# A change to a kernel

A Trainium2 kernel in raw Bass. Each change is traced through the code before it is run; then its result is given, and at the end why.

## The inputs

From the reference program:

~~~python
D_MODEL = 1024
BATCH = 1
SEQ = 512
DEPTH = 2
N_MIXERS = 2
HEAD_DIM = 128
N_MAIN_HEADS = 12
N_MEM_HEADS = 4
N_MEM = 256
INNER = (N_MAIN_HEADS + N_MEM_HEADS) * HEAD_DIM
MAIN_W = N_MAIN_HEADS * HEAD_DIM
MEM_W = N_MEM_HEADS * HEAD_DIM
RET_KEY_DIM = HEAD_DIM // 2
BLOCK_Q = 128
RET_CHUNK = 128
ROPE_BASE = 10000.0
EPS = 1e-6
NEG = -1e30
FOX_IN = 3 * MAIN_W + N_MAIN_HEADS + MEM_W + INNER
RET_IN = 2 * N_MAIN_HEADS * RET_KEY_DIM + MAIN_W + MEM_W + INNER
N_FOX = len(range(0, DEPTH, N_MIXERS))
N_RET = len(range(1, DEPTH, N_MIXERS))
DEPTH_2 = 1
GRID_W = 64
CTX_LEN = 256
D_HYENA = 512
D_GLA = D_MODEL - D_HYENA
GLA_HEADS = 4
GLA_DK = D_GLA // 2
GLA_DV = D_GLA
GLA_HEAD_DK = GLA_DK // GLA_HEADS
GLA_HEAD_DV = GLA_DV // GLA_HEADS
GATE_RANK = 16
GATE_NORMALIZER = 16.0
GLA_CHUNK = 64
SHORT_CONV = 3
FILTER_EMB = 33
FILTER_BANDS = (FILTER_EMB - 1) // 2
FILTER_HIDDEN = 64
FAST_DECAY_PCT = 0.3
SLOW_DECAY_PCT = 1.5
DECAY_TARGET = 1e-2
D_FF = 4 * D_MODEL
def setup_inputs(seed=0):
    out = dict(first_inputs(seed))
    for name, value in second_inputs(seed + 1).items():
        if name != "x":
            out[name + "_2"] = value
    return out
def setup_inputs(seed=0):
    import zlib
    import numpy as np
    out = dict(_drawn_inputs(seed))
    spreads = {}
    factors = {'mem_norm_g': 8.0,
     'ctx_2': 3.322,
     'c_ctx_2': 4.573,
     'conv_b_2': 4.389,
     'gk_w_fwd_2': 3.048,
     'gk_b_fwd_2': 8.0,
     'gk_w_bwd_2': 4.036,
     'gk_b_bwd_2': 8.0,
     'gla_norm_2': 8.0,
     'norm_mlp_2': 3.795}
    for name, (base, spread) in spreads.items():
        noise = np.random.default_rng([zlib.crc32(name.encode()), seed]).standard_normal(out[name].shape)
        drawn = base * np.exp(spread * noise) if base else spread * noise
        out[name] = __import__('jax').numpy.asarray(drawn.astype(out[name].dtype))
    for name, factor in factors.items():
        out[name] = (out[name] * factor).astype(out[name].dtype)
    return out
~~~

## The kernel

This version passes the check below. Parts that the changes do not touch are left out, as marked.

~~~python
import math
from contextlib import ExitStack
import numpy as np
import concourse.bass as bass
from concourse import mybir
ALU = mybir.AluOpType
ACT = mybir.ActivationFunctionType
AX = mybir.AxisListType
F32 = mybir.dt.float32
F32R = mybir.dt.float32r
BF16 = mybir.dt.bfloat16
U32 = mybir.dt.uint32
KB = 1024
BASE = 16640
NRAW, NW = 5, 3
T = 512
MAGIC = 12582912.0
TWO_PI_HI = 6.28125
TWO_PI_LO = 2.0 * math.pi - 6.28125
PI_BELOW = 3.1415925
PAR = {}
_at = 0
# ... lines 23 to 27 left out
NPAR = _at
class Count:
    def __init__(self, sem):
        self.sem, self.n = sem, 0
class Line:
    def __init__(self, count):
        self.count, self.work, self.seen = count, [], {}
    def wait(self, *marks):
        for c, v in marks:
            if self.seen.get(c, 0) < v:
                self.seen[c] = v
                self.work.append((None, c.sem, v))
    def quiet(self, f, *a, after=(), **k):
        self.wait(*after)
        self.work.append((f, a, k, None, 0))
    def do(self, f, *a, after=(), **k):
        self.wait(*after)
        self.count.n += 1
        self.work.append((f, a, k, self.count.sem, 1))
        return (self.count, self.count.n)
    def dma(self, f, dst, src, count, after=()):
        self.wait(*after)
        count.n += 16
        self.work.append((f, (dst, src), {}, count.sem, 16))
        return (count, count.n)
    def replay(self, eng):
        for w in self.work:
            if w[0] is None:
                eng.wait_ge(w[1], w[2])
            else:
                i = w[0](*w[1], **w[2])
                if w[3] is not None:
                    i.then_inc(w[3], w[4])
# ... lines 61 to 63 left out
    def __init__(self, ap):
        self.ap, self.free = ap, ()
def weight_plan():
    plan = []
    def pair(w, k0, k1, cols):
        for k in range(k0, k1, 4):
            plan.append(("w", w, k, cols))
    def ada(i):
        plan.append(("ada", i // 8, i % 8, None))
    left = list(range(47, -1, -1))
    for i in range(8):
        pair("kv%d" % (i // 4), 0, 8, (256 * (i % 4),))
    plan.append(("f", "fox", 0, None))
    for cols in [4620, 5132 + 1536, 4876, 5132 + 1792]:
        pair("fox", 0, 8, (cols,))
        ada(left.pop())
        ada(left.pop())
    for p in range(6):
        for cols in (1536 + 256 * p, 256 * p, 3072 + 256 * p, 5132 + 256 * p):
            pair("fox", 0, 8, (cols,))
            ada(left.pop())
            if p < 2:
                ada(left.pop())
    for n in range(4):
        for k in (12, 0, 4, 8):
            pair("out0", k, k + 4, (256 * n,))
            if left:
                ada(left.pop())
    for cols in [3072, 3584 + 1536, 3328, 3584 + 1792]:
        pair("ret", 0, 8, (cols,))
    for p in range(6):
        for cols in ((128 * p, 768 + 128 * p), (1536 + 256 * p,), (3584 + 256 * p,)):
            pair("ret", 0, 8, cols)
    for n in range(4):
        for k in (12, 0, 4, 8):
            pair("out1", k, k + 4, (256 * n,))
    for cols in (512, 1024, 768, 1280, 0, 256, 2560, 1536):
        pair("in2", 0, 8, (cols,))
    plan.append(("g", "in2", 0, None))
    for cols in (1792, 2048, 2304, 2816):
        pair("in2", 0, 8, (cols,))
    for n in range(4):
        pair("out2", 0, 8, (256 * n,))
    def up(g):
        for n in range(4):
            pair("up", 0, 8, (1024 * g + 256 * n,))
    def down(g):
        for n in range(4):
            pair("down", 8 * g, 8 * g + 8, (256 * n,))
    up(0)
    for g in range(1, 4):
        up(g)
        down(g - 1)
    down(3)
    return plan
def program(nc, a, out):
    with ExitStack() as stack:
        build(nc, a, out, stack)
def build(nc, a, out, stack):
    V, S, G, PE, SP = nc.vector, nc.scalar, nc.gpsimd, nc.tensor, nc.sync
    sems = []
    def count(name):
        c = Count(stack.enter_context(nc.semaphore(name)))
        sems.append(c)
        return c
    def at(name, shape, kb, dt=F32, extra=0):
        return nc.alloc_sbuf_tensor_at(name, shape, dt, offset=BASE + int(kb * KB) + extra)
    pe, dve, act, pool, sp = (Line(count("s_" + n)) for n in ("pe", "dve", "act", "pool", "sp"))
# ... lines 132 to 136 left out
    s_c = [count("s_c%d" % i) for i in range(12)]
    s_out = count("s_out")
    psum = stack.enter_context(nc.psum_tensor("banks", [128, 8, 512], F32))
# ... lines 140 to 142 left out
    X = at("X", [128, 8, T], 44)
    HH = at("HH", [128, 8, T], 60, F32R)
    HL = at("HL", [128, 8, T], 76, F32R)
    OH = at("OH", [128, 16, T], 92, F32R)
    OL = at("OL", [128, 16, T], 124, F32R)
# ... lines 148 to 161 left out
    eps, mod, modc = small["eps"], small["mod"], small["modc"]
    def P(name, i=0, n=1):
        o = PAR[name][0] + i
        return par[:, o:o + n]
    def copy(dst, src, after=()):
        return act.do(S.activation, dst, src, ACT.Copy, after=after)
    def copy_scaled(dst, src, scale, after=()):
        return act.do(S.activation, dst, src, ACT.Copy, scale=scale, after=after)
    def afn(dst, src, f, after=(), **k):
        return act.do(S.activation, dst, src, f, after=after, **k)
    def tt(dst, x, y, op, after=()):
        return dve.do(V.tensor_tensor, dst, x, y, op, after=after)
    def ts(dst, x, s1, s2, op0, op1=None, after=()):
        if op1 is None:
            return dve.do(V.tensor_scalar, dst, x, s1, None, op0, after=after)
        return dve.do(V.tensor_scalar, dst, x, s1, s2, op0, op1, after=after)
    def stt(dst, x, s, y, op0, op1, after=()):
        return dve.do(V.scalar_tensor_tensor, out=dst, in0=x, scalar=s, in1=y, op0=op0, op1=op1, after=after)
    def vcopy(dst, src, after=()):
        return dve.do(V.tensor_copy, dst, src, after=after)
    def mm(dst, w, x, start, stop, after=(), mark=False):
        f = pe.do if mark else pe.quiet
        return f(PE.matmul, dst, w, x, start=start, stop=stop, skip_group_check=True, after=after)
    def tr(dst, x, after=(), mark=False):
        f = pe.do if mark else pe.quiet
        return f(PE.transpose, dst, x, ident[:, :], after=after)
    bank = [Bank(psum[:, i, :]) for i in range(8)]
    lot = [0]
    def halves(t, h_dst, l_dst, after, bias=None):
        if bias is None:
            m = copy(h_dst, t, after=after)
            lot[0] += 1
            if lot[0] % 3:
                return pool.do(G.tensor_tensor, l_dst, t, h_dst.bitcast(F32), ALU.subtract, after=[m, *after])
            return tt(l_dst, t, h_dst.bitcast(F32), ALU.subtract, after=[m, *after])
        m = afn(h_dst, t, ACT.Identity, bias=bias, after=after)
        return stt(l_dst, t, bias, h_dst.bitcast(F32), ALU.add, ALU.subtract, after=[m, *after])
    plan = weight_plan()
    raw_free = [[] for _ in range(NRAW)]
    w_free = [[] for _ in range(NW)]
    landed, ready = {}, {}
    st = {"split": 0, "raw": 0, "take": 0, "nsplit": 0}
    later = []
    ada_acc = [at("ada0", [128, 1024], 140), at("ada1", [128, 1024], 144), at("ada2", [128, 1024], 201.5)]
    ada_mark, ada_free = [None, None, None], [[], [], []]
    silu_c = []
    def load_raw():
        i = st["raw"]
        if i >= len(plan):
            return
        st["raw"] += 1
        s = i % NRAW
        landed[i] = sp.dma(SP.dma_start, raw[:, s, :], a["wst"][i], s_raw[s], after=raw_free[s])
    def ada_reduce(which, dst, bias):
        def go():
            m = ada_mark[which]
            b = [bank[6], bank[7]]
            for h in range(2):
                for j in range(4):
                    k = tr(b[h].ap[:, 128 * j:128 * j + 128], ada_acc[which][:, 512 * h + 128 * j:512 * h + 128 * j + 128],
                           after=[m, *b[h].free], mark=(j == 3))
                r = dve.do(V.tensor_reduce, dst[:, 4 * h:4 * h + 4],
                           b[h].ap.rearrange("p (j q) -> p j q", j=4), AX.X, ALU.add, after=[k])
                b[h].free = [r]
            ada_free[which] = [k]
            ada_done.append(tt(dst, dst, bias, ALU.add, after=[r]))
# ... lines 228 to 260 left out
        m1 = copy(wh[:, q, :], raw[:, s, :], after=[m, *w_free[q]])
# ... lines 262 to 266 left out
    def take():
        u = st["take"]
        st["take"] += 1
        while st["nsplit"] <= u + 2 and split_next():
            pass
        while later and later[0][0] <= u:
            later.pop(0)[1]()
        return u % NW, ready[u]
    def release(q, m):
        w_free[q] = [m]
    def features(xh, xl, kts, n, first, last, after, banks, slot=None):
        q, m = slot or take()
        w = [wh[:, q, :].rearrange("p (k n) -> p k n", k=4), wl[:, q, :].rearrange("p (k n) -> p k n", k=4)]
# ... lines 280 to 291 left out
        if slot is None:
            release(q, e)
    def tokens(xh, xl, nt_tok, kh, after, banks, slot=None):
        q, m = slot or take()
        w = [wh[:, q, :].rearrange("p (k n) -> p k n", k=4), wl[:, q, :].rearrange("p (k n) -> p k n", k=4)]
# ... lines 297 to 308 left out
        return q, m, e
    def unit_f(xh, xl, n=T, after=(), banks=None):
        banks = banks or bank[0:2]
        for kh in range(2):
            features(xh, xl, range(4 * kh, 4 * kh + 4), n, kh == 0, kh == 1, after, banks)
    def unit_t(xh, xl, n=4, after=(), banks=None):
        banks = banks or bank[0:2]
        for kh in range(2):
            q, m, e = tokens(xh, xl, n, kh, after, banks)
            release(q, e)
    def take_128():
        q, m = take()
        w = [wh[:, q, :].rearrange("p (k n) -> p k n", k=8), wl[:, q, :].rearrange("p (k n) -> p k n", k=8)]
        return q, m, w
    def slot_128(q, m, w, xh, xl, n, after, b):
        for k in range(8):
            mm(b.ap[:, 0:n], w[0][:, k, :], xh[:, k, 0:n], k == 0, False, after=[m, after[k] if after else m, *b.free])
            mm(b.ap[:, 0:n], w[0][:, k, :], xl[:, k, 0:n], False, False)
            e = mm(b.ap[:, 0:n], w[1][:, k, :], xh[:, k, 0:n], False, k == 7, mark=(k == 7))
        b.done = e
        return e
    C0 = 167.5
    T1, T2 = at("T1", [128, T], C0 + 30), at("T2", [128, T], C0 + 32)
    R = at("R", [128, T], C0 + 38)
    ACC = at("ACC", [128, T], C0 + 24)
    ACC2 = at("ACC2", [128, T], C0 + 22)
    one = eps[:, 1:2]
    M = {}
    tfree = [[], []]
    turn = [0]
    def temp():
        turn[0] += 1
        i = turn[0] % 2
        return i, (T1, T2)[i], tfree[i]
    def add_square(t, n, first, after, acc=None, scale=1.0, name="acc"):
        acc = acc or ACC
        i, q, tf = temp()
        m = afn(q[:, 0:n], t, ACT.Square, after=[*after, *tf], scale=scale)
        if first:
            m = vcopy(acc[:, 0:n], q[:, 0:n], after=[m, *M.get(name + " free", [])])
        else:
            m = tt(acc[:, 0:n], acc[:, 0:n], q[:, 0:n], ALU.add, after=[m, M[name]])
        tfree[i] = [m]
        M[name] = m
    def rstd(src, after, n, dim, dst, dst_free, b):
        e = mm(b.ap[:, 0:n], ones[:, :], src, True, True, after=[*after, *b.free, M["cst"]], mark=True)
        m = afn(dst, b.ap[:, 0:n], ACT.Ln, after=[e, M["eps"], *dst_free], scale=1.0 / dim, bias=eps[:, 0:1])
        b.free = [m]
        return e, afn(dst, dst, ACT.Exp, after=[m], scale=-0.5)
    def acc_rstd(n, free=()):
        e, m = rstd(ACC[:, 0:n], [M["acc"]], n, 1024, R[:, 0:n], [*M.get("R free", []), *free], bank[6])
        M["acc free"] = [e]
        return m
    def normed(src, g, rm, n, xh, xl, after, bias=None, ks=range(8)):
        ms = []
        for k in ks:
            i, t, tf = temp()
            m = stt(t[:, 0:n], src[:, k, 0:n], g(k), R[:, 0:n], ALU.mult, ALU.mult, after=[rm, *tf, *after])
            h = halves(t[:, 0:n], xh[:, k, 0:n], xl[:, k, 0:n], [m, *after], None if bias is None else bias(k))
            tfree[i] = [h]
            ms.append(h)
        if ms:
            M["R free"] = [m]
        return Tiles(ms)
    MX = at("MX", [128, 8, 256], 148)
    MH, ML = at("MH", [128, 8, 256], 124, F32R), at("ML", [128, 8, 256], 132, F32R)
    maskf = at("maskf", [128, 128], 183.5)
    RM = at("RM", [128, 256], C0 + 8)
    m_par = sp.dma(SP.dma_start, par[:, :], a["par"], s_par)
    load_raw()
    m_mem = [sp.dma(SP.dma_start, MX[:, 4 * i:4 * i + 4, :], a["memT"][:, 4 * i:4 * i + 4, :], s_mem[i])
             for i in range(2)]
    load_raw()
    m_cst = sp.dma(SP.dma_start, ident[:, :], a["cst"][:, 0:128], s_c[0])
    m_cst = sp.dma(SP.dma_start, ones[:, :], a["cst"][:, 128:256], s_c[0])
    m_cst = sp.dma(SP.dma_start, maskf[:, :], a["cst"][:, 256:384], s_c[0])
    M["cst"], M["par"] = m_cst, m_par
    load_raw()
    m_x = sp.dma(SP.dma_start, X[:, :, :], a["xT"], s_x)
    for _ in range(NRAW - 3):
        load_raw()
    m = dve.do(V.memset, eps[:, 0:1], 1e-6)
    M["eps"] = dve.do(V.memset, one, 1.0)
    mem_h = Tiles()
    for k in range(8):
        m = copy_scaled(MH[:, k, :], MX[:, k, :], P("gm", k), [m_mem[k // 4], m_par])
        mem_h.append(stt(ML[:, k, :], MX[:, k, :], P("gm", k), MH[:, k, :].bitcast(F32), ALU.mult, ALU.subtract,
                         after=[m]))
        if k == 3:
            split_next()
    for k in range(8):
        add_square(MX[:, k, :], 256, k == 0, [m_mem[k // 4]])
    rcol = small["tq"]
    def mem_rstd():
        e, m = rstd(ACC[:, 0:256], [M["acc"]], 256, 1024, RM[:, :], [], bank[6])
        for t in range(2):
            e = mm(bank[7].ap[:, t:t + 1], ACC[:, 128 * t:128 * t + 128], ones[:, 0:1], t == 0, t == 1,
                   after=[*bank[7].free], mark=(t == 1))
        m2 = afn(rcol[:, 0:2], bank[7].ap[:, 0:2], ACT.Ln, after=[e], scale=1.0 / 1024, bias=eps[:, 0:1])
        bank[7].free = [m2]
        M["acc free"] = [e]
        return m, afn(rcol[:, 0:2], rcol[:, 0:2], ACT.Exp, after=[m2], scale=-0.5)
# ... lines 411 to 442 left out
    OFF = {0: 0, 1: T, 3: 896, 2: 1024}
    BK = {0: 2, 1: 3, 3: 3, 2: 4}
# ... lines 445 to 447 left out
    CB, CT = at("CB", [128, T], C0 + 26), at("CT", [128, T], C0 + 28)
    QSCALE = 1.0 / math.sqrt(128.0)
    mx, nmx, sm, rs = small["mx"], small["nmx"], small["sum"], small["rs"]
    def region(j):
        o = 0 if j != 3 else 384
        return bank[BK[j]], bank[BK[j]].ap[:, o:o + T - 128 * j]
    def gate_in(j, after, dst):
        i, t, tf = temp()
        m = afn(t[:, :], bank[j].ap, ACT.Tanh, after=[bank[j].done, *tf], scale=0.5)
        m = stt(dst, t[:, :], 1.0, bank[j].ap, ALU.add, ALU.mult, after=[m, *after])
        tfree[i] = [m]
        bank[j].free = [m]
        return m
    def store_v(after):
        es = []
        for t in range(2):
            dst, src = Vt[:, 2 * t:2 * t + 2, :], bank[t].ap.rearrange("p (t n) -> p t n", t=2)
            f = copy if t == 0 else vcopy
            es.append(f(dst, src, after=[bank[t].done, *after]))
            bank[t].free = [es[-1]]
        M["v"] = es
    def attend(h, v, b):
        for j in range(4):
            o = OFF[j]
            n = T - 128 * j
            e = mm(b.ap[:, 128 * j:T], v(j), PT[:, o:o + n], j == 0, j == 3,
                   after=[M["pt", j], *M["v"], *b.free], mark=(j == 3))
        M["o", h] = M["pt read"] = e
        M["v read"] = e
    def finish(tile, gate, gm, e, b):
        i, t, tf = temp()
        m = stt(t[:, :], b.ap, 0.5, gate, ALU.mult, ALU.mult, after=[e, *gm, *tf])
        b.free = [m]
        h = halves(t[:, :], OH[:, tile, :], OL[:, tile, :], [m])
        tfree[i] = [h]
        M["oh", tile] = h
        M["z read"] = m
# ... lines 485 to 507 left out
    def mem_turn(h):
        S4 = Sm.rearrange("p (i m) -> p i m", i=4)
        for j in range(2):
            b = bank[(4, 7)[j]]
            for i in range(4):
                e = tr(b.ap[:, 128 * i:128 * i + 128], S4[:, i, 128 * j:128 * j + 128],
                       after=[M["s"], *b.free], mark=(i == 3))
            M["pt", j] = (copy, vcopy)[j](PT[:, T * j:T * j + T], b.ap, after=[e, *M.get("pt readers", [])])
            b.free = [M["pt", j]]
        M["s read"] = [e]
    def mem_attend(l, h):
        b = bank[5]
        for j in range(2):
            e = mm(b.ap, vm[l][:, j, 128 * h:128 * h + 128], PT[:, T * j:T * j + T], j == 0, j == 1,
                   after=[M["pt", j], *b.free], mark=(j == 1))
        M["pt readers"] = [e]
        finish(12 + h, Zt[:, h % 2, :], [M["z", h % 2]], e, b)
    def project_out(l, steps):
        for n in range(4):
# ... lines 527 to 531 left out
            for j in range(2):
# ... lines 533 to 537 left out
                if l == 1:
                    add_square(X[:, t, :], T, t == 0, [m, *M["pt readers"]], ACC2, P("gf", t), "acc2")
    def store_q(j, scale, after):
        b = bank[j]
        M["q", j] = afn(Qt[:, j, :], b.ap, ACT.Copy, after=[b.done, *after], scale=scale)
        b.free = [M["q", j]]
# ... lines 544 to 572 left out
    bank[0].free = [m2]
# ... lines 574 to 586 left out
    bank[6].free = [M["cq"]]
# ... lines 588 to 594 left out
        bank[7].free = [cb]
# ... lines 596 to 604 left out
        free = {2: [], 3: [], 4: []}
# ... lines 606 to 624 left out
    BK_Q = {3: 2, 2: 3, 0: 3, 1: 4}
    OFF_Q = {3: 0, 2: 0, 0: 384, 1: 0}
    OFF_S = {3: 0, 2: T, 0: 896, 1: 1024}
# ... lines 628 to 641 left out
    def main_attend(h, b):
        attend(h, lambda j: Vt[:, j, 128 * (h % 2):128 * (h % 2) + 128], b)
        M["pt readers"] = [M["pt read"]]
    def fox_attend(h):
        main_attend(h, bank[5])
        finish(h, Zt[:, h % 2, :], [M["z", h % 2]], M["o", h], bank[5])
# ... lines 648 to 674 left out
    M["R free"] = [M["v read"], *M["R free"]]
    def next_h(g, bias=None, extra=()):
        rm = acc_rstd(T)
        return normed(X, g, rm, T, HH, HL, [M["x", 7], M["pe"], *extra], bias)
    M["pe"] = bank[1].done
    hs = next_h(lambda k: P("g1", k))
    QA, QB, KR = at("QA", [128, T], C0), at("QB", [128, T], C0 + 2), at("KR", [128, T], C0 + 4)
    QX, KX = at("QX", [128, T], C0 + 6), at("KX", [128, T], C0 + 16)
    QS, KS_ = at("QS", [128, T], C0 + 18), at("KSw", [128, T], C0 + 26)
    DT = [at("D%d" % i, [128, T], C0 + 34 + 2 * i) for i in range(2)]
    SQ = at("SQ", [128, T], C0 + 28)
    COS, SIN = at("COS", [128, T], 144), at("SIN", [128, T], 146)
# ... lines 687 to 690 left out
    def load_d(h):
        if h < 12:
            M["d"][h] = sp.dma(SP.dma_start, DT[h % 2][:, :], a["dec"][h], s_d[h % 2], after=d_free[h % 2])
# ... lines 694 to 704 left out
        bank[0].free, bank[1].free = [mq], [mk]
# ... lines 706 to 711 left out
        i, t, tf = temp()
        m1 = tt(t[:, :], QX[:, :], COS[:, :], ALU.mult, after=[mq, m_cos, *tf])
# ... lines 714 to 716 left out
        tfree[i] = [M["q"]]
        M["qx free"] = [M["q"]]
        i, t, tf = temp()
        m1 = tt(t[:, :], KX[:, :], COS[:, :], ALU.mult, after=[mk, *tf])
        m2 = tt(KS_[:, :], KS_[:, :], SIN[:, :], ALU.mult, after=[sk])
        M["k"] = tt(KR[:, :], t[:, :], KS_[:, :], ALU.add, after=[m1, m2])
        tfree[i] = [M["k"]]
# ... lines 724 to 742 left out
    def ret_attend(h):
        b = bank[(5, 7)[h % 2]]
        main_attend(h, b)
        M["sq"] = afn(SQ[:, :], b.ap, ACT.Square, after=[M["o", h], *M.get("sq free", [M["pe"]])])
    def ret_norm(h):
        e, m = rstd(SQ[:, :], [M["sq"]], T, 128, R[:, :], M["R free"], bank[6])
        M["sq free"] = [e]
        m = tt(R[:, :], R[:, :], Zt[:, h % 2, :], ALU.mult, after=[m, M["z", h % 2]])
        finish(h, R[:, :], [m], m, bank[(5, 7)[h % 2]])
        M["R free"] = [M["z read"]]
# ... lines 753 to 771 left out
    UR, US = at("UR", [128, 4, T], C0), at("US", [128, 4, T], C0 + 8)
    FW = at("FW", [128, 3, 128], C0 + 18)
    FO, FH, EN = at("FO", [128, 1024], 156), at("FH", [128, T], 160), at("EN", [128, T], 162)
    FA, FZ, DEL = at("FA", [128, T], C0 + 26), at("FZ", [128, T], C0 + 34), at("DEL", [128, T], C0 + 36)
# ... lines 776 to 782 left out
    W = FZ
    def filter_layer(l):
        e = mm(bank[2].ap, FW[:, l, :], fs["src"][:, :], True, True, after=[fs["m"], *bank[2].free], mark=True)
        m = ts(FH[:, :], bank[2].ap, P("fb", l), P("fr"), ALU.add, ALU.mult, after=[e, *loads])
        bank[2].free = [m]
        m2 = ts(FA[:, :], FH[:, :], 0.5 / math.pi, MAGIC, ALU.mult, ALU.add, after=[m])
        m2 = ts(FA[:, :], FA[:, :], MAGIC, None, ALU.subtract, after=[m2])
        m = stt(FH[:, :], FA[:, :], -TWO_PI_HI, FH[:, :], ALU.mult, ALU.add, after=[m2])
        m = stt(FH[:, :], FA[:, :], -TWO_PI_LO, FH[:, :], ALU.mult, ALU.add, after=[m])
        m = ts(FH[:, :], FH[:, :], PI_BELOW, -PI_BELOW, ALU.min, ALU.max, after=[m])
        fs["m"] = afn(FH[:, :], FH[:, :], ACT.Sin, after=[m])
        fs["src"], fs["w"] = FH, [e]
    def filter_taps(t):
        es = [mm(bank[2 + d].ap, FH[:, 128 * t:128 * t + 128], FO[:, T * d:T * d + T], True, True,
                 after=[fs["m"], m_fo, *bank[2 + d].free], mark=True) for d in range(2)]
        m_w = afn(W[:, :], DEL[:, :], ACT.Exp, after=[m_fo, *fs["w"]], scale=P("nt", t))
        m0 = tt(FA[:, :], bank[2].ap, W[:, :], ALU.mult, after=[es[0], m_w, *fs["hp"][-1:]])
        m1 = tt(A1[:, :], bank[3].ap, W[:, :], ALU.mult, after=[es[1], m_w])
        bank[2].free, bank[3].free = [m0], [m1]
# ... lines 802 to 817 left out
    def filter_norm():
        for c in range(4):
            e = mm(bank[4].ap[:, c:c + 1], EN[:, 128 * c:128 * c + 128], ones[:, 0:1], c == 0, c == 3,
                   after=[M["en"], *bank[4].free], mark=(c == 3))
        m = afn(chs, bank[4].ap[:, 0:4], ACT.Ln, after=[e], bias=eps[:, 0:1])
        bank[4].free = [m]
        m = afn(chs, chs, ACT.Exp, after=[m], scale=-0.5)
        M["chs"] = ts(chs, chs, 4.0 / 1024.0, None, ALU.mult, after=[m])
        fs["en"] = e
    steps = {(0, 0): [lambda: ret_attend(11)], (0, 2): [lambda: ret_norm(11)], (3, 1): [filter_norm]}
    for i, at_step in enumerate(((1, 0), (1, 1), (1, 2))):
        steps[at_step] = [lambda i=i: filter_layer(i)]
    for i, at_step in enumerate(((2, 0), (2, 1), (2, 2), (3, 0))):
        steps[at_step] = [lambda i=i: filter_taps(i)]
    project_out(1, steps)
    m_hp, en_read = fs["hp"], fs["en"]
    PEL = bank[1].done
    FT, IT = at("FT", [128, 4, 2, 256], 124), at("IT", [128, 2, 2, T], 132)
    KS = at("KS", [128, 8, T], 140)
    UT = at("UT", [128, 4, T], 156)
    UK = at("UK", [128, 4, T], C0 + 16)
    X1 = at("X1", [128, 2, T], C0 + 26)
    m_ft = sp.dma(SP.dma_start, FT[:, :, :, :], a["dft"], s_c[5], after=[PEL])
    m_it = sp.dma(SP.dma_start, IT[:, :, :, :], a["idft"], s_c[10])
    gx, gxc, gx2 = small["gx"], small["gxc"], small["gx2"]
    stt(gx[:, :], mod[:, 8:16], 1.0, P("gmix", 0, 8), ALU.add, ALU.mult, after=ada_done)
    stt(gx2[:, :], mod[:, 32:40], 1.0, P("gmlp", 0, 8), ALU.add, ALU.mult)
    M["gx"] = stt(gxc[:, :], modc[:, 8:16], 1.0, P("gmix", 0, 8), ALU.add, ALU.mult)
    e2 = mm(bank[7].ap, ones[:, :], ACC2[:, :], True, True, after=[M["acc2"], *bank[7].free], mark=True)
    rm = acc_rstd(T)
    i, t, tf = temp()
    m = tt(t[:, :], R[:, :], R[:, :], ALU.mult, after=[rm, *tf])
    m = tt(t[:, :], bank[7].ap, t[:, :], ALU.mult, after=[m, e2])
    bank[7].free, tfree[i] = [m], [m]
    R2 = at("R2", [128, T], C0 + 20)
    m = afn(R2[:, :], t[:, :], ACT.Ln, after=[m], scale=1.0 / 1024, bias=eps[:, 0:1])
    tfree[i] = [m]
    rm2 = afn(R2[:, :], R2[:, :], ACT.Exp, after=[m], scale=-0.5)
    x_h = Tiles()
    for k in range(8):
        M["x", k] = stt(X[:, k, :], X[:, k, :], P("gf", k), R[:, :], ALU.mult, ALU.mult, after=[rm, M["x", 7]])
        i, t, tf = temp()
        m = stt(t[:, :], X[:, k, :], gx[:, k:k + 1], R2[:, :], ALU.mult, ALU.mult, after=[rm2, *tf, M["x", k], M["gx"]])
        h = halves(t[:, :], HH[:, k, :], HL[:, k, :], [m, PEL], mod[:, k:k + 1])
        tfree[i] = [h]
        x_h.append(h)
    M["R free"], r2_read = [M["x", 7]], m
    def phases(x_cos, x_sin, ft, after, banks):
        es = []
        for n, (x, cs, k0) in enumerate(((x_cos, 0, 0), (x_cos, 0, 2), (x_sin, 1, 0), (x_sin, 1, 2))):
            b = banks[n]
            for k in (k0, k0 + 1):
                e = mm(b.ap, FT[:, k, cs, 128 * ft:128 * ft + 128], x[:, k, :], k == k0, k == k0 + 1,
                       after=[m_ft, *after, *b.free], mark=(k == k0 + 1))
            es.append(e)
        return es
    for ft in range(2):
        banks = bank[2:6] if ft == 0 else [bank[0], bank[1], bank[6], bank[7]]
        es = phases(UR, US, ft, [m_hp[-1]], banks)
        for n in range(4):
            m = (copy, vcopy)[n % 2](KS[:, 4 * ft + n, :], banks[n].ap, after=[es[n], PEL])
            banks[n].free = [m]
            M["k", ft, n] = m
    for k in range(2):
        e = mm(bank[2].ap[0:1, :], FT[:, k, 1, 0:1], UR[:, k, :], k == 0, k == 1, after=[*bank[2].free], mark=(k == 1))
    M["k", 0, 2] = vcopy(KS[0:1, 2, :], bank[2].ap[0:1, :], after=[e, M["k", 0, 2]])
    bank[2].free = [M["k", 0, 2]]
    k_done = e
    def conv(j, c, dst, after):
        b3, d3 = (v.rearrange("p (r w) -> p r w", w=64) for v in (bank[j].ap, dst))
        m = afn(dst, bank[j].ap, ACT.Identity, after=[bank[j].done, *after], scale=P("cw", 12 + c), bias=P("cb", c))
        m = stt(d3[:, :, 1:64], b3[:, :, 0:63], P("cw", c), d3[:, :, 1:64], ALU.mult, ALU.add, after=[m])
        m = stt(d3[:, :, 0:63], b3[:, :, 1:64], P("cw", 24 + c), d3[:, :, 0:63], ALU.mult, ALU.add, after=[m])
        bank[j].free = [m]
        return m
    for half in range(2):
        unit_f(HH, HL, T, x_h)
        x1 = [conv(j, 4 + 2 * half + j, X1[:, j, :], [M["acc free"][0], m_hp[-1], k_done, e2]) for j in range(2)]
        unit_f(HH, HL)
        for j in range(2):
            c = 2 * half + j
            i, t, tf = temp()
            m = conv(j, 8 + c, t[:, :], tf)
            m = tt(UT[:, c, :], t[:, :], X1[:, j, :], ALU.mult, after=[m, x1[j], en_read])
            tfree[i] = [m]
            b = bank[2 + c]
            for k in range(4):
                ut = UT[:, c, :].rearrange("p (n two) -> p two n", two=2)[:, k // 2, 128 * (k % 2):128 * (k % 2) + 128]
                e = tr(b.ap[:, 128 * k:128 * k + 128], ut, after=[m, *b.free], mark=(k == 3))
            M["uk", c] = (copy, vcopy)[j](UK[:, :, 128 * c:128 * c + 128], b.ap.rearrange("p (k q) -> p k q", k=4),
                                          after=[e, k_done, r2_read])
            b.free = [M["uk", c]]
    us = [M["uk", c] for c in range(4)]
    Y = at("Y", [128, 8, T], C0)
    TM = [at("TM%d" % n, [128, T], C0 + o) for n, o in enumerate((26, 28, 34, 36))]
    tm_free, tm_turn = [[m], [m], [m_hp[-1]], [m_hp[-1]]], [0]
    def times(b, k, after, dst=None):
        if dst is not None:
            return None, dst, tt(dst, b.ap, k, ALU.mult, after=after)
        tm_turn[0] += 1
        n = tm_turn[0] % 4
        return n, TM[n][:, :], tt(TM[n][:, :], b.ap, k, ALU.mult, after=[*after, *tm_free[n]])
    def product(ft, banks, es):
        ec, oc, ez, oz = zip(banks, es)
        kec, koc, kez, koz = (KS[:, 4 * ft + n, :] for n in range(4))
        ks = [M["k", ft, n] for n in range(4)]
        for n, op, parts in ((2, ALU.add, ((ec, kez), (ez, kec), (oc, koz), (oz, koc))),
                             (3, ALU.add, ((ec, koz), (ez, koc), (oc, kez), (oz, kec))),
                             (0, ALU.subtract, ((ec, kec), (oc, koc), (ez, kez), (oz, koz))),
                             (1, ALU.subtract, ((ec, koc), (oc, kec), (ez, koz), (oz, kez)))):
            y = Y[:, 4 * ft + n, :]
            _, _, m0 = times(parts[0][0][0], parts[0][1], [parts[0][0][1], *ks, k_done], y)
            n1, t1, m1 = times(parts[1][0][0], parts[1][1], [parts[1][0][1]])
            m0 = tt(y, y, t1, ALU.add, after=[m0, m1])
            tm_free[n1] = [m0]
            n2, t2, m2 = times(parts[2][0][0], parts[2][1], [parts[2][0][1]])
            n3, t3, m3 = times(parts[3][0][0], parts[3][1], [parts[3][0][1]])
            if ft == 0 and n == 0:
                m3 = tt(Y[0:1, 2, :], t2[0:1, :], t3[0:1, :], ALU.subtract, after=[m3, m2, M["y", 0, 2]])
                M["y", 0, 2] = m3
            m3 = tt(t2, t2, t3, ALU.add, after=[m2, m3])
            if ft == 0 and n == 1:
                m3 = M["y", 0, 3] = vcopy(Y[0:1, 3, :], t2[0:1, :], after=[m3, M["y", 0, 3]])
            if ft == 0 and n < 2:
                m3 = dve.do(V.memset, t2[0:1, :], 0.0, after=[m3])
            tm_free[n3] = [m3]
            m = pool.do(G.tensor_tensor, y, y, t2, op, after=[m3, m0])
            tm_free[n2] = [m]
            M["y", ft, n] = m
        for b in banks:
            b.free = [m2, m3]
    banks = [bank[2:6], [bank[6], bank[7], bank[2], bank[3]]]
    es = [None, None]
    es[0] = phases(UK, UK, 0, us, banks[0])
    product(0, banks[0], es[0])
    es[1] = phases(UK, UK, 1, us, banks[1])
    product(1, banks[1], es[1])
    uk_read = es[1][3]
    x0 = []
    for half in range(2):
        bb = bank[0:2] if half == 0 else bank[4:6]
        unit_f(HH, HL, banks=bb)
        for j in range(2):
            x0.append(conv(4 * half + j, 2 * half + j, UK[:, 2 * half + j, :], [uk_read]))
    YH, YL = at("YH", [128, 8, T], 92, F32R), at("YL", [128, 8, T], 108, F32R)
    for c in range(4):
        b = bank[(2, 3, 6, 7)[c]]
        for par_ in range(2):
            for cs in range(2):
                for ft in range(2):
                    last = par_ == 1 and cs == 1 and ft == 1
                    e = mm(b.ap[:, 256 * par_:256 * par_ + 256], Y[:, 4 * ft + 2 * cs + par_, 128 * c:128 * c + 128],
                           IT[:, ft, cs, 256 * par_:256 * par_ + 256], par_ + cs + ft == 0, last,
                           after=[M["y", ft, 2 * cs + par_], m_it, *b.free], mark=last)
        i, t, tf = temp()
        m1 = afn(t[:, :].rearrange("p (n two) -> p two n", two=2), b.ap.rearrange("p (two n) -> p two n", two=2),
                 ACT.Copy, after=[e, M["chs"], *tf], scale=chs[:, c:c + 1])
        b.free = [m1]
        m1 = stt(t[:, :], UT[:, c, :], P("hb", c), t[:, :], ALU.mult, ALU.add, after=[m1])
        m1 = tt(t[:, :], t[:, :], UK[:, c, :], ALU.mult, after=[m1, *x0])
        tfree[i] = [halves(t[:, :], YH[:, c, :], YL[:, c, :], [m1])]
        M["yh", c] = tfree[i][0]
    inv_done, x0_read = e, m1
    CX = at("CX", [128, 8, 256], 140)
    CH, CL = at("CH", [128, 8, 256], 124, F32R), at("CL", [128, 8, 256], 132, F32R)
    m_cx = sp.dma(SP.dma_start, CX[:, :, :], a["ctxT"], s_c[7], after=[inv_done])
    qT, kT = at("qT", [128, 2, T], 140), at("kT", [128, 2, T], 144)
    KK, VV = at("KK", [128, 4, 256], 148), at("VV", [128, 4, T], 152)
    GR, GW = at("GR", [128, T], 160), at("GW", [128, 2, 256], 162)
    OG, LG = at("OG", [128, 4, T], C0), at("LG", [128, 2, 4, 256], C0 + 8)
    KC, VC = at("KC", [128, 2, 256], C0 + 16), at("VC", [128, 2, T], C0 + 18)
    LC, GC = at("LC", [128, 2, 2, 256], C0 + 22), at("GC", [128, 256], C0 + 26)
    MS = at("MS", [128, 6, 128], C0 + 34)
    unit_f(HH, HL)
    for j in range(2):
        M["og", j] = gate_in(j, [inv_done], OG[:, j, :])
    for k in range(8):
        add_square(CX[:, k, :], 256, k == 0, [m_cx, x0_read])
    rm = acc_rstd(256)
    c_h = normed(CX, lambda k: gxc[:, k:k + 1], rm, 256, CH, CL, [inv_done, M["gx"]], lambda k: modc[:, k:k + 1])
    cx_read = M["R free"][0]
    wide = [x0_read, cx_read, M["acc free"][0]]
    m_gw = sp.dma(SP.dma_start, GW[:, :, :], a["gkw"], s_c[8], after=wide)
    m_ms = sp.dma(SP.dma_start, MS[:, :, :], a["masks"], s_c[9])
    unit_f(HH, HL)
    for j in range(2):
        m = act.do(S.activation, qT[:, j, :], bank[j].ap, ACT.Copy, scale=0.125, after=[bank[j].done, cx_read])
        bank[j].free = [m]
        M["qT", j] = m
    q, m, w = take_128()
    slot_128(q, m, w, HH, HL, T, (), bank[0])
    e = slot_128(q, m, w, CH, CL, 256, c_h, bank[1])
    release(q, e)
    m = copy(GR[:, :], bank[0].ap, after=[bank[0].done, *wide])
    bank[0].free = [m]
    g1 = dve.do(V.memset, GR[32:33, :], 1.0, after=[m])
    m = copy(GC[:, :], bank[1].ap[:, 0:256], after=[e])
    bank[1].free = [m]
    g2 = dve.do(V.memset, GC[32:33, :], 1.0, after=[m])
    def log_gates(b, src, t0, d, dst, ready):
        for t in range(2):
            e = mm(b.ap[:, 256 * t:256 * t + 256], src[:, 128 * (t0 + t):128 * (t0 + t) + 128], GW[:, d, :], t == 0, t == 1,
                   after=[ready, m_gw, *b.free], mark=(t == 1))
        i, t, tf = temp()
        m = afn(t[:, :], b.ap, ACT.Abs, after=[e, *tf])
        m = afn(t[:, :], t[:, :], ACT.Exp, after=[m], scale=-1.0)
        m = afn(t[:, :], t[:, :], ACT.Ln, after=[m], bias=one)
        m = stt(dst, b.ap, 0.0, t[:, :], ALU.min, ALU.subtract, after=[m, *wide])
        tfree[i] = [m]
        b.free = [m]
        return m
# ... lines 1029 to 1032 left out
    def both(kh, fm, b_ctx):
        q, m = take()
        if fm:
            features(HH, HL, range(4 * kh, 4 * kh + 4), T, kh == 0, kh == 1, (), bank[0:2], (q, m))
        else:
            tokens(HH, HL, 4, kh, (), bank[0:2], (q, m))
        _, _, e = tokens(CH, CL, 2, kh, c_h, [b_ctx], (q, m))
        release(q, e)
# ... lines 1041 to 1044 left out
        bank[j].free = [M["kT", j]]
    M["kc"] = copy(KC[:, :, :], bank[4].ap.rearrange("p (t n) -> p t n", t=2), after=[bank[4].done, *wide])
    bank[4].free = [M["kc"]]
    for half in range(2):
# ... lines 1049 to 1056 left out
        bank[4].free = [M["vc", half]]
# ... lines 1058 to 1071 left out
    QG = [[at("QG%d%d" % (d, h), [128, T], 60 + 4 * d + 2 * h) for h in range(2)] for d in range(2)]
    KI = [at("KI%d" % d, [128, T], 68 + 2 * d) for d in range(2)]
    KE = [[at("KE%d%d" % (d, h), [128, 4, 128], 72 + 4 * d + 2 * h) for h in range(2)] for d in range(2)]
    EP = [at("EP%d" % d, [128, T], 80 + 2 * d) for d in range(2)]
    AT = [at("AT%d" % d, [128, T], 84 + 2 * d) for d in range(2)]
    KEC = at("KEC", [128, 2, 128], 88)
    EM = [at("EM%d" % n, [128, T], o) for n, o in enumerate((89, 160, 162))]
    em_free, em_turn = [[h_dead], [M["lg"]], [M["lg"]]], [0]
    SS = [at("SS%d" % d, [128, 8, 256], 124 + 8 * d) for d in range(2)]
# ... lines 1081 to 1094 left out
    def em():
        em_turn[0] += 1
        n = em_turn[0] % 3
        return n, EM[n], em_free[n]
# ... lines 1099 to 1104 left out
        m1 = afn(EP[d][:, :], b.ap, ACT.Exp, after=[e, *qg_free[d]], scale=0.0625)
        n, x, xf = em()
        m2 = afn(x[:, :], b.ap, ACT.Exp, after=[e, *xf], scale=-0.0625)
        b.free = [m2]
# ... lines 1109 to 1121 left out
        b.free = [m2]
# ... lines 1123 to 1144 left out
        b.free = [M["ss", d]]
    def gla_step(i, d, n):
        c = n if d == 0 else 7 - n
        b = bank[6 + d]
        e = mm(b.ap[:, 0:256], KE[d][c % 2][:, c // 2, :], VV[:, c // 2, 256 * i:256 * i + 256], True, True,
               after=[M["ke", d], *vs, *b.free], mark=True)
        last = 64 * c + (63 if d == 0 else 0)
        M["ss", d] = stt(SS[d][:, n + 1, :], SS[d][:, n, :], EP[d][:, last:last + 1], b.ap[:, 0:256],
                         ALU.mult, ALU.add, after=[e, M["ss", d], M["ep", d]])
        b.free = [M["ss", d]]
    def gla_scores(h):
        for d in range(2):
            b = bank[2 + d]
            for t in range(4):
                c = slice(128 * t, 128 * t + 128)
                e = mm(b.ap[:, c], KI[d][:, c], QG[d][h][:, c], t == 0, t == 3,
                       after=[M["qk", d], *b.free], mark=(t == 3))
            mask = MS[:, d:d + 1, :].bitcast(U32).to_broadcast([128, 4, 128])
            m = dve.do(V.copy_predicated, AT[d][:, :].rearrange("p (t n) -> p t n", t=4), mask,
                       b.ap.rearrange("p (t n) -> p t n", t=4), after=[e, *at_free[d]])
            b.free = [m]
            M["at", d] = m
# ... lines 1167 to 1180 left out
        it, t, tf = temp()
# ... lines 1182 to 1187 left out
        e2, m = rstd(t[:, :], [m], T, 128, R[:, :], M["R free"], bank[6 + h])
        m = stt(R[:, :], R[:, :], P("gn"), OG[:, head, :], ALU.mult, ALU.mult, after=[m, M["og", head]])
        tfree[it] = [e2]
        it, t, tf = temp()
        m = stt(t[:, :], b.ap, 0.5, R[:, :], ALU.mult, ALU.mult, after=[m, *tf])
        b.free = [m]
        M["R free"] = [m]
        M["yh", 4 + head] = halves(t[:, :], YH[:, 4 + head, :], YL[:, 4 + head, :], [m])
        tfree[it] = [M["yh", 4 + head]]
# ... lines 1197 to 1228 left out
    rm = acc_rstd(T)
    x_h = normed(X, lambda k: gx2[:, k:k + 1], rm, T, HH, HL, [M["x", 7], y_dead], lambda k: mod[:, 24 + k:25 + k])
    FHI = [at("FHI%d" % g, [128, 8, T], 92 + 32 * g, F32R) for g in range(2)]
    FLO = [at("FLO%d" % g, [128, 8, T], 108 + 32 * g, F32R) for g in range(2)]
    f_free = [[y_dead], [y_dead]]
    def up(g):
        for n in range(4):
            unit_f(HH, HL, T, x_h)
            for j in range(2):
                i, t, tf = temp()
                m = afn(t[:, :], bank[j].ap, ACT.Relu, after=[bank[j].done, *tf])
                bank[j].free = [m]
                m = tt(t[:, :], t[:, :], t[:, :], ALU.mult, after=[m])
                k = 2 * n + j
                M["f", g, k] = halves(t[:, :], FHI[g % 2][:, k, :], FLO[g % 2][:, k, :], [m, *f_free[g % 2]])
                tfree[i] = [M["f", g, k]]
# ... lines 1245 to 1263 left out
    rm = acc_rstd(T)
    for k in range(8):
        m = stt(X[:, k, :], X[:, k, :], P("gfin", k), R[:, :], ALU.mult, ALU.mult, after=[rm, M["x", 7]])
        stored = sp.dma(SP.dma_start, out[:, k, :], X[:, k, :], s_out, after=[m])
    sp.wait(stored)
    with nc.Block() as block:
        @block.tensor
        def _(eng):
            pe.replay(eng)
        @block.vector
        def _(eng):
            dve.replay(eng)
        @block.scalar
        def _(eng):
            act.replay(eng)
        @block.gpsimd
        def _(eng):
            pool.replay(eng)
        @block.sync
        def _(eng):
            sp.replay(eng)
def constants():
# ... lines 1286 to 1316 left out
    fz = np.concatenate([z, np.tile(delta[None], (128, 1))], 1)
# ... lines 1318 to 1323 left out
    def feats(v, w=None):
        v = v.reshape(-1)
        w = w or v.size // 128
        o = np.zeros((128 * w,), v.dtype)
        o[:v.size] = v
        return o.reshape(w, 128).T
    f32 = np.float32
    par = np.zeros((128, NPAR), f32)
    def put(name, v):
        o, w = PAR[name]
        par[:v.shape[0], o:o + v.shape[1]] = v
# ... lines 1335 to 1362 left out
    def turned(v):
        return np.ascontiguousarray(v[0].T.reshape(8, 128, -1).transpose(1, 0, 2))
# ... lines 1365 to 1377 left out
def kernel(**inputs):
    import concourse.bacc as bacc
    from concourse.bass_utils import run_bass_kernel_spmd
    nc = bacc.Bacc("TRN2", target_bir_lowering=False, num_devices=1)
    arrays = layout(inputs)
    aps = {k: nc.dram_tensor(k + "_dram", v.shape, mybir.dt.from_np(v.dtype), kind="ExternalInput").ap()
           for k, v in arrays.items()}
    out = nc.dram_tensor("out_dram", (128, 8, T), F32, kind="ExternalOutput").ap()
    program(nc, aps, out)
    r = run_bass_kernel_spmd(nc, [{k + "_dram": v for k, v in arrays.items()}], core_ids=[0])
    y = r.results[0]["out_dram"]
    return np.ascontiguousarray(y.transpose(2, 1, 0).reshape(1, T, 1024))
~~~

## The check

Each version is built for the chip and then run in the instruction-level simulator with its race detector on. The run must end, and the outputs must be finite and agree with the reference within bounds. A version can fail by a data race, a semaphore race, a deadlock, NaN or inf, wrong values, a read of memory that it has not written, or a refusal by the build. The simulator fills memory that was never written with NaN and refuses most reads of bytes that still belong to an earlier tile.

## Change 1, to the kernel above

~~~diff
--- before.py
+++ after.py
@@ -188,14 +188,18 @@
     bank = [Bank(psum[:, i, :]) for i in range(8)]
     lot = [0]
     def halves(t, h_dst, l_dst, after, bias=None):
+        return low_half(t, h_dst, l_dst, high_half(t, h_dst, after, bias), after, bias)
+    def high_half(t, h_dst, after, bias=None):
         if bias is None:
-            m = copy(h_dst, t, after=after)
-            lot[0] += 1
-            if lot[0] % 3:
-                return pool.do(G.tensor_tensor, l_dst, t, h_dst.bitcast(F32), ALU.subtract, after=[m, *after])
-            return tt(l_dst, t, h_dst.bitcast(F32), ALU.subtract, after=[m, *after])
-        m = afn(h_dst, t, ACT.Identity, bias=bias, after=after)
-        return stt(l_dst, t, bias, h_dst.bitcast(F32), ALU.add, ALU.subtract, after=[m, *after])
+            return copy(h_dst, t, after=after)
+        return afn(h_dst, t, ACT.Identity, bias=bias, after=after)
+    def low_half(t, h_dst, l_dst, m, after, bias=None):
+        if bias is not None:
+            return stt(l_dst, t, bias, h_dst.bitcast(F32), ALU.add, ALU.subtract, after=[m, *after])
+        lot[0] += 1
+        if lot[0] % 3:
+            return pool.do(G.tensor_tensor, l_dst, t, h_dst.bitcast(F32), ALU.subtract, after=[m, *after])
+        return tt(l_dst, t, h_dst.bitcast(F32), ALU.subtract, after=[m, *after])
     plan = weight_plan()
     raw_free = [[] for _ in range(NRAW)]
     w_free = [[] for _ in range(NW)]
@@ -359,17 +363,26 @@
         e, m = rstd(ACC[:, 0:n], [M["acc"]], n, 1024, R[:, 0:n], [*M.get("R free", []), *free], bank[6])
         M["acc free"] = [e]
         return m
-    def normed(src, g, rm, n, xh, xl, after, bias=None, ks=range(8)):
-        ms = []
+    def normed(src, g, rm, n, xh, xl, after, bias=None, ks=range(8), before=None, scale=None):
+        scale = scale or R
+        ms, low = Tiles(), []
+        def finish_low():
+            i, *a = low.pop()
+            ms.append(low_half(*a))
+            tfree[i] = [ms[-1]]
         for k in ks:
+            mb = [before(k)] if before else []
             i, t, tf = temp()
-            m = stt(t[:, 0:n], src[:, k, 0:n], g(k), R[:, 0:n], ALU.mult, ALU.mult, after=[rm, *tf, *after])
-            h = halves(t[:, 0:n], xh[:, k, 0:n], xl[:, k, 0:n], [m, *after], None if bias is None else bias(k))
-            tfree[i] = [h]
-            ms.append(h)
-        if ms:
+            m = stt(t[:, 0:n], src[:, k, 0:n], g(k), scale[:, 0:n], ALU.mult, ALU.mult, after=[rm, *tf, *after, *mb])
+            b = None if bias is None else bias(k)
+            mh = high_half(t[:, 0:n], xh[:, k, 0:n], [m, *after], b)
+            if low:
+                finish_low()
+            low.append((i, t[:, 0:n], xh[:, k, 0:n], xl[:, k, 0:n], mh, [m, *after], b))
+        if low:
+            finish_low()
             M["R free"] = [m]
-        return Tiles(ms)
+        return ms
     MX = at("MX", [128, 8, 256], 148)
     MH, ML = at("MH", [128, 8, 256], 124, F32R), at("ML", [128, 8, 256], 132, F32R)
     maskf = at("maskf", [128, 128], 183.5)
@@ -853,15 +866,13 @@
     m = afn(R2[:, :], t[:, :], ACT.Ln, after=[m], scale=1.0 / 1024, bias=eps[:, 0:1])
     tfree[i] = [m]
     rm2 = afn(R2[:, :], R2[:, :], ACT.Exp, after=[m], scale=-0.5)
-    x_h = Tiles()
-    for k in range(8):
-        M["x", k] = stt(X[:, k, :], X[:, k, :], P("gf", k), R[:, :], ALU.mult, ALU.mult, after=[rm, M["x", 7]])
-        i, t, tf = temp()
-        m = stt(t[:, :], X[:, k, :], gx[:, k:k + 1], R2[:, :], ALU.mult, ALU.mult, after=[rm2, *tf, M["x", k], M["gx"]])
-        h = halves(t[:, :], HH[:, k, :], HL[:, k, :], [m, PEL], mod[:, k:k + 1])
-        tfree[i] = [h]
-        x_h.append(h)
-    M["R free"], r2_read = [M["x", 7]], m
+    def final_norm(k):
+        M["x", k] = stt(X[:, k, :], X[:, k, :], P("gf", k), R[:, :], ALU.mult, ALU.mult, after=[rm, x_done])
+        return M["x", k]
+    x_done = M["x", 7]
+    x_h = normed(X, lambda k: gx[:, k:k + 1], rm2, T, HH, HL, [PEL, M["gx"]], lambda k: mod[:, k:k + 1],
+                 before=final_norm, scale=R2)
+    r2_read = M["R free"][0]
     def phases(x_cos, x_sin, ft, after, banks):
         es = []
         for n, (x, cs, k0) in enumerate(((x_cos, 0, 0), (x_cos, 0, 2), (x_sin, 1, 0), (x_sin, 1, 2))):
@@ -890,9 +901,23 @@
         m = stt(d3[:, :, 0:63], b3[:, :, 1:64], P("cw", 24 + c), d3[:, :, 0:63], ALU.mult, ALU.add, after=[m])
         bank[j].free = [m]
         return m
+    X0 = at("X0", [128, 4, T], 100)
+    def turn_u(c, m):
+        b = bank[2 + c]
+        for k in range(4):
+            ut = UT[:, c, :].rearrange("p (n two) -> p two n", two=2)[:, k // 2, 128 * (k % 2):128 * (k % 2) + 128]
+            e = tr(b.ap[:, 128 * k:128 * k + 128], ut, after=[m, *b.free], mark=(k == 3))
+        M["uk", c] = (copy, vcopy)[c % 2](UK[:, :, 128 * c:128 * c + 128], b.ap.rearrange("p (k q) -> p k q", k=4),
+                                          after=[e, k_done, r2_read])
+        b.free = [M["uk", c]]
+    x0, turns, x1_read = [], [], []
     for half in range(2):
         unit_f(HH, HL, T, x_h)
-        x1 = [conv(j, 4 + 2 * half + j, X1[:, j, :], [M["acc free"][0], m_hp[-1], k_done, e2]) for j in range(2)]
+        x1 = [conv(j, 4 + 2 * half + j, X1[:, j, :], [M["acc free"][0], m_hp[-1], k_done, e2, *x1_read]) for j in range(2)]
+        if half:
+            for f in turns:
+                f()
+        turns = []
         unit_f(HH, HL)
         for j in range(2):
             c = 2 * half + j
@@ -900,17 +925,16 @@
             m = conv(j, 8 + c, t[:, :], tf)
             m = tt(UT[:, c, :], t[:, :], X1[:, j, :], ALU.mult, after=[m, x1[j], en_read])
             tfree[i] = [m]
-            b = bank[2 + c]
-            for k in range(4):
-                ut = UT[:, c, :].rearrange("p (n two) -> p two n", two=2)[:, k // 2, 128 * (k % 2):128 * (k % 2) + 128]
-                e = tr(b.ap[:, 128 * k:128 * k + 128], ut, after=[m, *b.free], mark=(k == 3))
-            M["uk", c] = (copy, vcopy)[j](UK[:, :, 128 * c:128 * c + 128], b.ap.rearrange("p (k q) -> p k q", k=4),
-                                          after=[e, k_done, r2_read])
-            b.free = [M["uk", c]]
+            turns.append(lambda c=c, m=m: turn_u(c, m))
+        x1_read = [m]
+    unit_f(HH, HL)
+    for f in turns:
+        f()
+    x0 += [conv(j, j, X0[:, j, :], [PEL]) for j in range(2)]
     us = [M["uk", c] for c in range(4)]
     Y = at("Y", [128, 8, T], C0)
-    TM = [at("TM%d" % n, [128, T], C0 + o) for n, o in enumerate((26, 28, 34, 36))]
-    tm_free, tm_turn = [[m], [m], [m_hp[-1]], [m_hp[-1]]], [0]
+    TM = [at("TM%d" % n, [128, T], 116 + 2 * n) for n in range(4)]
+    tm_free, tm_turn = [[PEL], [PEL], [PEL], [PEL]], [0]
     def times(b, k, after, dst=None):
         if dst is not None:
             return None, dst, tt(dst, b.ap, k, ALU.mult, after=after)
@@ -946,22 +970,22 @@
             M["y", ft, n] = m
         for b in banks:
             b.free = [m2, m3]
-    banks = [bank[2:6], [bank[6], bank[7], bank[2], bank[3]]]
-    es = [None, None]
-    es[0] = phases(UK, UK, 0, us, banks[0])
-    product(0, banks[0], es[0])
-    es[1] = phases(UK, UK, 1, us, banks[1])
-    product(1, banks[1], es[1])
-    uk_read = es[1][3]
-    x0 = []
-    for half in range(2):
-        bb = bank[0:2] if half == 0 else bank[4:6]
-        unit_f(HH, HL, banks=bb)
-        for j in range(2):
-            x0.append(conv(4 * half + j, 2 * half + j, UK[:, 2 * half + j, :], [uk_read]))
+    banks = [[bank[6], bank[7], bank[2], bank[3]], [bank[4], bank[5], bank[6], bank[7]]]
+    es = phases(UK, UK, 0, us, banks[0])
+    product(0, banks[0], es)
+    unit_f(HH, HL)
+    x0 += [conv(j, 2 + j, X0[:, 2 + j, :], [PEL]) for j in range(2)]
+    es = phases(UK, UK, 1, us, banks[1])
+    product(1, banks[1], es)
+    og_banks = bank[2:4]
+    unit_f(HH, HL, banks=og_banks)
+    CX = at("CX", [128, 8, 256], 140)
+    m_cx = sp.dma(SP.dma_start, CX[:, :, :], a["ctxT"], s_c[7], after=[M["y", ft, n] for ft in range(2) for n in range(4)])
+    for k in range(8):
+        add_square(CX[:, k, :], 256, k == 0, [m_cx])
     YH, YL = at("YH", [128, 8, T], 92, F32R), at("YL", [128, 8, T], 108, F32R)
     for c in range(4):
-        b = bank[(2, 3, 6, 7)[c]]
+        b = bank[4 + c]
         for par_ in range(2):
             for cs in range(2):
                 for ft in range(2):
@@ -974,13 +998,11 @@
                  ACT.Copy, after=[e, M["chs"], *tf], scale=chs[:, c:c + 1])
         b.free = [m1]
         m1 = stt(t[:, :], UT[:, c, :], P("hb", c), t[:, :], ALU.mult, ALU.add, after=[m1])
-        m1 = tt(t[:, :], t[:, :], UK[:, c, :], ALU.mult, after=[m1, *x0])
+        m1 = tt(t[:, :], t[:, :], X0[:, c, :], ALU.mult, after=[m1, *x0])
         tfree[i] = [halves(t[:, :], YH[:, c, :], YL[:, c, :], [m1])]
         M["yh", c] = tfree[i][0]
     inv_done, x0_read = e, m1
-    CX = at("CX", [128, 8, 256], 140)
     CH, CL = at("CH", [128, 8, 256], 124, F32R), at("CL", [128, 8, 256], 132, F32R)
-    m_cx = sp.dma(SP.dma_start, CX[:, :, :], a["ctxT"], s_c[7], after=[inv_done])
     qT, kT = at("qT", [128, 2, T], 140), at("kT", [128, 2, T], 144)
     KK, VV = at("KK", [128, 4, 256], 148), at("VV", [128, 4, T], 152)
     GR, GW = at("GR", [128, T], 160), at("GW", [128, 2, 256], 162)
@@ -988,11 +1010,8 @@
     KC, VC = at("KC", [128, 2, 256], C0 + 16), at("VC", [128, 2, T], C0 + 18)
     LC, GC = at("LC", [128, 2, 2, 256], C0 + 22), at("GC", [128, 256], C0 + 26)
     MS = at("MS", [128, 6, 128], C0 + 34)
-    unit_f(HH, HL)
     for j in range(2):
-        M["og", j] = gate_in(j, [inv_done], OG[:, j, :])
-    for k in range(8):
-        add_square(CX[:, k, :], 256, k == 0, [m_cx, x0_read])
+        M["og", j] = gate_in(2 + j, [inv_done], OG[:, j, :])
     rm = acc_rstd(256)
     c_h = normed(CX, lambda k: gxc[:, k:k + 1], rm, 256, CH, CL, [inv_done, M["gx"]], lambda k: modc[:, k:k + 1])
     cx_read = M["R free"][0]
~~~

### Trace

1. The hunks, in diff order.
 - `halves` becomes `high_half` (ACT) then `low_half` (Pool or DVE). Operands and the `lot` rule are kept.
 - `normed` issues the low half one tile late. It gains `before` and `scale` and returns a `Tiles`.
 - The x_h loop becomes `normed(..., before=final_norm, scale=R2)`, touching X, T1/T2, HH/HL and R/R2.
 - X0 is new at 100 KB. `turn_u` delays the UT transposes (banks 2..5), and X1 gets `x1_read`.
 - TM moves from C0+26.. to 116..124, with its free marks set to PEL.
 - The spectral section uses banks 6,7,2,3 and then 4,5,6,7. The x0 convs write X0 and og goes to banks 2,3.
 - The CX load (140) and its squares move before the inverse, and the inverse uses banks 4..7.
 - `gate_in(2 + j)` replaces `gate_in(j)`.

2. Does the split of `halves` change any emission? Without a bias it is copy, `lot` increment, then Pool or DVE with `after=[m, *after]`. With a bias it is Identity, then stt. Each argument lands in its old place, so `halves` itself emits the same list.

3. Can `normed` overwrite a temp slot whose low half is still pending? There are two slots.
 - k=0: slot a; stt, high 0; `low` is empty, so 0 is appended.
 - k=1: slot b; stt, high 1; `finish_low` emits low 0 and sets `tfree[a]`; 1 is appended.
 - k=2: `temp()` returns slot a with `tf` = low 0. The stt waits for it. Then low 1 is emitted, setting `tfree[b]`.
 - k=7: slot b, with `tf` = low 5, set in trip 6. Low 6 follows, and low 7 comes after the loop.

 `final_norm` takes no temp, so the alternation holds. The tuple `(i, t, xh, xl, mh, [m, *after], b)` matches the parameters of `low_half` once `i` is stripped. `ms` gets one low mark per tile in k order, as `x_h[k]` needs. Each low mark follows a wait on its high mark.

4. Is `Tiles` safe for `ms[-1]`? Its definition is in left-out lines. `Tiles(ms)` and `mem_h.append` in the old code show list behaviour, and nothing printed indexes it differently. `scale or R` needs a truthy handle. `acc = acc or ACC` already receives ACC2, whose sum is then read from ACC2 itself, so a handle is truthy.

5. The x_h call. `x_done = M["x", 7]` is bound before `normed` runs, so the first `final_norm` does not see a changed entry. X[k] is scaled by gf under `rm`. The next stt waits on `*mb` (the new `M["x", k]`), on `rm2` and on `M["gx"]`. It reads R2 and `gx` as before. Is R released correctly? `M["R free"] = [m]` is the stt of k=7, which waits for `M["x", 7]`, the last reader of R. `r2_read` is the same stt, the last reader of R2. The high halves carry PEL, as before.

6. Weight order. The plan for in2 begins 512, 1024, 768, 1280, 0, 256, 2560, 1536. The units now are x1, v, x1, v, x0 (0,1), x0 (2,3), og, q. That is the same sequence, so every `take()` still gets its own columns. The conv indices 0,1 and then 2,3 land in X0 tiles 0..3.

7. X1 reuse across halves. Formerly, transposes of half 0 held PE back before the next x1 unit; now they come later. What protects X1? The last `m` of half 0 is the tt for j=1 on DVE, and the j=0 tt has an earlier count. `x1_read = [m]` goes into both convs of half 1, whose first instruction is the ACT write of X1. That wait replaces the lost order.

8. Delayed transposes. Half 0 appends c=0,1 with bound `m`. They run after the second x1 unit, and then `turns = []`. Half 1 appends c=2,3, which run after the first x0 unit. All four `M["uk", c]` exist before `us` is formed. The UK write (C0+16..24) waits `k_done, r2_read`. R2 at C0+20 and ACC2 at C0+22 lie in that range. The ACC2 read `e2` is a PE matmul before `k_done`, and the Trainium skill's tensor engine page says matmuls complete in program order.

9. X0 in bytes. T=512 fp32 is 2 KB a tile, so X0 is 100..108 KB, over OH tiles 4..7. The convs wait PEL, the mark of the last output projection unit. YH is 92..108: tiles 0..3 are 92..100 and miss X0, while tiles 4..7 are X0's bytes. Those are written by `halves` after a late DVE `m`. The DVE reads of X0 have lower counts, so that one semaphore wait covers them. The X0 read waits `*x0`, all four conv marks.

10. TM in bytes: 116..124 is OH tiles 12..15, dead after PEL, ending where FT begins at 124. YL tiles 0..3 are 108..116 and clear it. Tiles 4..7 overlap TM, whose last readers are DVE and Pool in `product`. Do those finish first? Each Pool mark `M["y", ft, n]` is waited by an inverse matmul, then ACT waits `e`, DVE follows, and the late YL writes follow that. The chain closes. X1 no longer shares bytes with TM, so dropping the `[m]` marks loses nothing.

11. PSUM banks.
 - Phases 0 use 6,7 (KS copies waited) and 2,3 (UK copies waited). `product` sets their free marks.
 - The second x0 unit uses 0,1, freed by the first x0 convs.
 - Phases 1 use 4,5 (uk 2,3 copied) and 6,7 (product 0).
 - og uses 2,3, waiting product 0. The inverse, c=0..3, uses 4..7 after product 1.
 - `gate_in(2 + j)` reads banks 2,3, which nothing else takes meanwhile. `acc_rstd(256)` takes 6 after the inverse's `b.free = [m1]`.
 - The q unit uses 0,1 after the second x0 convs.

 The inside of `features` is partly left out; the printed callers rely on its `b.done` and `b.free` for other banks as well.

12. The early CX load is 8 KB at 140..148, over KS tiles 0..3. Are their readers finished? They are the DVE multiplies of product 0, and the DMA waits all eight `M["y", ft, n]`. Each such Pool add waits `m3` and `m0`, which follow the reads of KS. IT (132..140), which the inverse still reads, is outside, so `inv_done` is not needed. SP stalls on Pool there, but every wait names an instruction emitted earlier, and weight loads already queued precede the DMA. No cycle can form.

13. The early squares. ACC is C0+24..26; UK ends at C0+24 and Y at C0+16, so the inverse reads nothing there. The first vcopy waits `M["acc free"]`, the earlier R sum. The Square waits `m_cx`. The temps return through `tfree` before the inverse loop takes them. `acc_rstd(256)` waits `M["acc"]`, and `normed` on CX keeps `inv_done` before writing CH/CL over FT/IT.

14. Removed waits. `uk_read` protected conv writes into UK; those now go to X0. KC, VC and LC reuse UK's bytes under `wide`, whose `x0_read` follows the inverse and so both phases. `m_ms` has no wait of its own, but SP has passed `wide` for `m_gw`. OG still waits `inv_done` before covering Y. The tail of the GLA part is left out, and no printed line there uses a removed name.

15. Weighing: no fault was found. The riskiest new access is the ACT write of X1 in half 1, closed by `*x1_read`. Next is the CX load over KS, closed by the eight `M["y", ft, n]` marks. The arithmetic is unchanged, so the forecast is a pass.

Verdict before the run: it passes the check (chance of passing: 88 in 100).

### Result

The version passed the check.

## Why change 1 passed

A near version failed with a data race:

~~~text
RaceCondition: Single-core race (core 0)
WRITE(X1_128) without proper synchronization with prior op READ(X1_128) which is DVE instruction #766, but this WRITE is only synchronized with DVE instructions through #765.
Prior Instruction I-10143 : DVE TensorTensor wait:S[s_dve]>=765 out=[dt.float32@UT_126_set+512:[[2048, 128], [1, 512]]] in=[dt.float32@T2_84_set:[[512, 128], [1, 512]], dt.float32@X1_128_set+512:[[1024, 128], [1, 512]]] op=AluOpType.mult  update:S[s_dve]++1
[cut]
~~~

From that version to this one:

~~~diff
--- before.py
+++ after.py
@@ -911,8 +911,8 @@
                                           after=[e, k_done, r2_read])
         b.free = [M["uk", c]]
-    x0, turns = [], []
+    x0, turns, x1_read = [], [], []
     for half in range(2):
         unit_f(HH, HL, T, x_h)
-        x1 = [conv(j, 4 + 2 * half + j, X1[:, j, :], [M["acc free"][0], m_hp[-1], k_done, e2]) for j in range(2)]
+        x1 = [conv(j, 4 + 2 * half + j, X1[:, j, :], [M["acc free"][0], m_hp[-1], k_done, e2, *x1_read]) for j in range(2)]
         if half:
             for f in turns:
@@ -927,4 +927,5 @@
             tfree[i] = [m]
             turns.append(lambda c=c, m=m: turn_u(c, m))
+        x1_read = [m]
     unit_f(HH, HL)
     for f in turns:
~~~

The change could most easily have broken at the reuse of X1 in half 1. In the kernel before the change the transposes of half 0 stood before the next `unit_f` on PE, with `after=[m, *b.free]`, where `m` is the UT multiply that reads X1. The half 1 conv waits `bank[j].done`, so it inherited that wait through PE. Deferring them into `turns` removes it: of the conv and multiply chain, PE then waits only for `bank[j].free`, which `conv` sets before the multiply.

The near version shows this gap. Its prior read is DVE #766, a multiply from `X1_128_set+512` into `UT_126_set+512`: tile 1 of each, so c=1 in half 0. It waited for 765, the last stt of its conv and the value in `bank[1].free`. The X1 write was ordered only through 765. The message cuts the writer; it is likely the ACT Identity for j=1 in half 1.

`x1_read = [m]` records the multiply, and `*x1_read` makes the half 1 convs wait for it. One mark covers both tiles, since the j=0 multiply has a lower DVE count. The rule comes from the message and the code: a write on one engine over a compute read on another must be synchronized at least through that read (the mark of a later compute instruction of the reading engine covers it too), not only through the instruction before it.

The trace in hindsight. Step 7 decided it: it named the lost PE order and closed it with `x1_read`; the near version's message confirms that need. Step 12's "Each such Pool add waits `m3` and `m0`" is false for two of the eight marks: in `product(0, ...)` `M["y", 0, 2]` and `M["y", 0, 3]` are reassigned to a DVE subtract and a DVE `vcopy`, so six are Pool marks. Step 10's "Each Pool mark `M["y", ft, n]`" has the same slip. Both DVE instructions wait for the earlier Pool marks, so the closures stand. Step 4 rested on the left-out `Tiles`, step 11 on `features`, and step 14's LC and VC waits partly on left-out lines. The pass settles these doubts for the simulator only; a chip run is not run.

To carry over. When a change defers instructions whose wait also ordered a later overwrite through another engine, check that the overwrite still waits, directly or through other engines, for the buffer's last reader or, if that reader is a compute instruction, a later compute instruction or drain of its engine; a bank's free mark taken one instruction earlier does not cover it.
